# A change to a kernel

A Trainium2 kernel in raw Bass. Each change is traced through the code before it is run; then its result is given, and at the end why.

## The inputs

From the reference program:

~~~python
D_MODEL = 1024
BATCH = 1
SEQ = 512
DEPTH = 2
DEC_BATCH = 8
DEC_SEQ = 4
PAST_LEN = 2048
PAGE_SIZE = 128
N_AB = (DEPTH + 1) // 2
N_C = DEPTH // 2
CONV_W = D_MODEL // 2
CONV_K = 3
N_HEADS = 8
NOPE_DIM = 64
ROPE_DIM = 32
V_DIM = 64
KV_RANK = 256
Q_RANK = 384
ROPE_THETA = 10000.0
ATTN_SCALE = (NOPE_DIM + ROPE_DIM) ** -0.5
Q_BLOCK = 128
MIX_WIDTH_AB = CONV_W + N_HEADS * V_DIM
IN_AB = 3 * CONV_W + Q_RANK + KV_RANK + ROPE_DIM
CHUNK = 128
GMLP_WIDTH = D_MODEL
GMLP_GROUPS = 8
GMLP_GROUP_W = GMLP_WIDTH // GMLP_GROUPS
D_FF = 4 * D_MODEL
PLE_DIM = 256
EPS = 1e-6
kernel_name = 'hybrid_conv_mla_gmlp_decoder_step'
~~~

The reference program's inputs, by name, type and shape:

~~~text
x_prompt: float32 [1, 512, 1024]
x_sample: float32 [8, 4, 1024]
cache_ckv: float32 [1, 160, 128, 256]
cache_kpe: float32 [1, 160, 128, 32]
state_conv: float32 [1, 8, 2, 512]
page_table: int32 [8, 16]
p_prompt: float32 [2, 1, 512, 256]
p_sample: float32 [2, 8, 4, 256]
norm_mix: float32 [2, 1024]
w_in_ab: float32 [1, 1024, 2208]
conv_w: float32 [1, 3, 512]
q_norm: float32 [1, 384]
w_uq: float32 [1, 384, 768]
kv_norm: float32 [1, 256]
w_uk: float32 [1, 256, 8, 64]
w_uv: float32 [1, 256, 8, 64]
w_out_ab: float32 [1, 1024, 1024]
w_in_c: float32 [1, 1024, 2048]
v_norm: float32 [1, 1024]
w_s: float32 [1, 8, 128, 128]
b_s: float32 [1, 8, 128]
w_out_c: float32 [1, 1024, 1024]
norm_ffn: float32 [2, 1024]
w_ff1: float32 [2, 1024, 4096]
w_ff2: float32 [2, 4096, 1024]
norm_ple: float32 [2, 1024]
w_ple_gate: float32 [2, 1024, 1024]
w_ple: float32 [2, 256, 1024]
norm_f: float32 [1024]
~~~

## The kernel

This version passes the check below. Parts that the changes do not touch are left out, as marked.

~~~python
from contextlib import ExitStack
import numpy as np
import concourse.bass as bass
from concourse import mybir
P = 128
D = 1024
KD = D // P
TP, NB, TD = 512, 8, 4
TS = NB * TD
T = TP + TS
TH = T // 2
CW, H, NOPE, ROPE, VD, R, QR = 512, 8, 64, 32, 64, 256, 384
PAGE, NPG, POOL, PAST = 128, 16, 160, 2048
DFF, PLE = 4096, 256
EPS = 1e-6
SCALE = float(NOPE + ROPE) ** -0.5
UNIT = 2048
SLOTS = 4
U_INAB, N_INAB = 0, 9
U_OUTAB = U_INAB + N_INAB
U_FFN = [U_OUTAB + 4, 0]
U_PLE = [U_FFN[0] + 32, 0]
U_INC = U_PLE[0] + 5
U_OUTC = U_INC + 8
U_FFN[1] = U_OUTC + 4
U_PLE[1] = U_FFN[1] + 32
N_UNITS = U_PLE[1] + 5
T_N0 = 2
T_COL = [0, 1, 3, 4, 5, 6, 7, 10, 11, 21, 22, 23, 24, 25, 26, 27, 28, 29]
T_NQ, T_NKV = 8, 9
T_UQ = 12
T_QL = T_UQ + 8
# ... lines 33 to 50 stand in the diff
T_NF = T_GATE[1] + 8
H_OUTAB = 0
H_FFN = [8, 0]
H_GATE = [16, 0]
H_OUTC = 24
H_FFN[1] = 32
H_GATE[1] = 40
# ... lines 58 to 80 stand in the diff
def build(nc, a):
    F = mybir.dt.float32
    ACT = mybir.ActivationFunctionType
    ALU = mybir.AluOpType
    AX = mybir.AxisListType.X
    ctx = ExitStack()
    with ctx:
        def sb(name, shape, dt=F):
            return ctx.enter_context(nc.sbuf_tensor(name, shape, dt))
        def sem(name):
            return ctx.enter_context(nc.semaphore(name))
        h = sb("h", [P, KD, T])
        A = sb("A", [P, KD, T])
        B = sb("B", [P, KD, T])
        XIN, HID = (A, B), (B, A)
        ring = sb("ring", [P, SLOTS, UNIT])
        rbuf = sb("rbuf", [P, 2, T])
        sq = sb("sq", [P, 2, T])
        ssum = sb("ssum", [P, T])
        rstd = sb("rstd", [P, T])
        arena = sb("arena", [P, 27432])
        stage = arena[:, 0:9792].rearrange("p (c t) -> p c t", c=18)
        attw = arena[:, 9792:16192]
        S = arena[:, 16192:26432]
        gains = sb("gains", [P, 84])
        ones = sb("ones", [P, P])
        ident = sb("ident", [P, P])
# ... lines 108 to 111 left out
        psum = ctx.enter_context(nc.psum_tensor("psum", [P, 8, 512], F))
        gain = lambda n, k: gains[:, 8 * n + k:8 * n + k + 1]
# ... lines 114 to 127 left out
        PW = PAST + 32
# ... lines 129 to 146 left out
        vn = arena[:, 26432:26472]
# ... lines 148 to 152 left out
        bias = attw[:, 1280:2560].rearrange("p (g t) -> p g t", g=8)
        wsM = attw[:, 2560:3584].rearrange("p (g t) -> p g t", g=8)
        wsSM = attw[0:32, 3584:3840].rearrange("p (g t) -> p g t", g=8)
        v_slot = lambda s: s % 8 if s % 8 < 6 else s % 2
        v_use = lambda s: (0 if s < 6 else 1 if s < 8 else 2 if s < 10 else 1 if s < 14 else 3)
        v_buf = lambda i: vring[:, i, :, :] if i < 2 else ring[:, (i - 1) % SLOTS, :].rearrange("p (b n) -> p b n", b=4)
        UPS = TP + 2
        ups = lambda c, o, n: up[:, c % 2, UPS:UPS + 48].rearrange("p (b t) -> p b t", b=NB)[:, :, o:o + n]
        tok = lambda x: x.rearrange("p (b t) -> p b t", b=NB)
        rope = B
# ... lines 163 to 180 stand in the diff
        halves = lambda x: x.rearrange("p (a t) -> p a t", a=2)
        pv = lambda t: slot(t)[:, :, 0:TH]
        w_loaded = [sem(f"w_loaded{i}") for i in range(SLOTS)]
# ... lines 184 to 195 left out
        psum_full = sem("psum_full")
        psum_free = sem("psum_free")
        x_ready = sem("x_ready")
        sq_ready = sem("sq_ready")
        sum_step = sem("sum_step")
# ... lines 201 to 203 left out
        h_done = sem("h_done")
        hid_ready = sem("hid_ready")
        act_x = sem("act_x")
# ... lines 207 to 218 left out
        k_scored = sem("k_scored")
# ... lines 220 to 225 left out
        v_used = sem("v_used")
# ... lines 227 to 232 left out
        sy_ready = sem("sy_ready")
        prod = sem("prod")
        wsum_ready = sem("wsum_ready")
        xt_ready = sem("xt_ready")
        ht_ready = sem("ht_ready")
# ... lines 238 to 243 stand in the diff
        c12_ready = sem("c12_ready")
        relu_done = sem("relu_done")
        hid11_ready = sem("hid11_ready")
        hid12_ready = sem("hid12_ready")
        hid2_ready = sem("hid2_ready")
        scale_ready = sem("scale_ready")
        stored = sem("stored")
        block = ctx.enter_context(nc.Block())
# ... lines 252 to 263 stand in the diff
            xT = a["xT"].rearrange("(k p) t -> p k t", p=P)
            for i in range(4):
                sp.dma_start(h[:, 2 * i:2 * i + 2, :], xT[:, 2 * i:2 * i + 2, :]).then_inc(x_loaded[i], 16)
# ... lines 267 to 269 left out
            sp.dma_start(ident[:], a["ident"]).then_inc(c_loaded, 16)
# ... lines 271 to 351 left out
        def _(pe):
            def free(t):
                if t >= 4:
                    pe.wait_ge(psum_free, t - 3 if t >= T_OUTAB else t - 2)
            def ones_tile(t, chunks):
                free(t)
                for n, c in enumerate(chunks):
                    for i in range(2):
                        last = pe.matmul(slot(t)[:, i, 0:TH], ones[:], c[:, TH * i:TH * i + TH],
                                         start=n == 0, stop=n == len(chunks) - 1)
                last.then_inc(psum_full, 1)
            def tile(t, lhs, x, ks, x_sem=None, x_base=0, q=None, q_tiles=0, q_x=0):
# ... lines 364 to 367 left out
                for k in range(ks):
                    if x_sem is not None:
                        pe.wait_ge(x_sem, x_base + k + 1 if q is None or not q_x else q * q_x + (x_base + k + 1))
                    for i in range(2):
                        w = lhs(k)
                        last = pe.matmul(slot(t)[0:w.shape[-1], i, 0:TH], w, x[:, k, TH * i:TH * i + TH],
# ... lines 374 to 376 left out
            def unit_tiles(u, t, n, x, x_sem, x_base, q=None, q_x=0):
                if q is None:
                    pe.wait_ge(w_loaded[u % SLOTS], 16 * (u // SLOTS + 1))
                else:
                    pe.wait_ge(w_loaded[u % SLOTS], q * 32 + 16 * (u // SLOTS + 1))
                w = ring[:, u % SLOTS, :].rearrange("p (k m) -> p k m", k=KD)
                for j in range(n):
                    tile(t + j, lambda k: w[:, k, j * P:(j + 1) * P], x, KD, x_sem, x_base, q, 16, q_x)
            def product(g, n, lhs, x, x_sem, x_at):
                if 7 * g + n >= BANKS:
                    gb, nb = divmod(7 * g + n - BANKS, 7)
                    if nb == P1:
                        pe.wait_ge(p1_read, gb + 1)
                    else:
                        pe.wait_ge(dve_read, 6 * gb + READ.index(nb) + 1)
                for c in range(4):
                    if x_sem is not None:
# ... lines 394 to 424 stand in the diff
            def ple(l):
                u = U_PLE[l]
                pe.wait_ge(pemb_loaded, 16 * (l + 1))
                pe.wait_ge(w_loaded[u % SLOTS], 16 * (u // SLOTS + 1))
# ... lines 429 to 435 stand in the diff
                for j in range(4):
                    unit_tiles(u + 1 + j, T_GATE[l] + 2 * j, 2, XIN[l], x_ready, 8 * (2 + 3 * l))
            def in_ab(n):
                u = n // 2
                if n % 2 == 0:
                    pe.wait_ge(w_loaded[u % SLOTS], 16 * (u // SLOTS + 1))
# ... lines 442 to 568 left out
            for n in range(NPR + 2):
# ... lines 570 to 586 left out
                if n >= 2:
# ... lines 588 to 591 left out
                    for j in range(i + 1):
                        last = pe.matmul(yb, vtok[:, j, hd * VD:(hd + 1) * VD],
# ... lines 594 to 597 left out
            for hd in range(H):
                for c in range(2):
                    last = pe.matmul(psum[64 * (hd % 2):64 * (hd % 2) + 64, 4, 32 * (hd // 2):32 * (hd // 2) + 32],
                                     wuv[:, c, hd * VD:(hd + 1) * VD], ol[:, c, :, hd, :],
                                     start=c == 0, stop=c == 1)
            last.then_inc(sy_full, 1)
# ... lines 604 to 646 stand in the diff
            ones_tile(T_NF, [ssum[:, :]])
        @block.scalar
        def _(act):
            def norm_chunk(n, h_base, X, m):
                if h_base is not None:
                    act.wait_ge(h_done, h_base + m + 1)
                act.activation(X[:, m, :], h[:, m, :], ACT.Copy, scale=gain(n, m)).then_inc(x_ready, 1)
                if 8 * n + m >= 2:
                    act.wait_ge(sum_step, 8 * n + m - 1)
                act.activation(sq[:, m % 2, :], h[:, m, :], ACT.Square).then_inc(sq_ready, 1)
            def norm_in(n, h_base, last_reader, X):
                if last_reader:
                    act.wait_ge(psum_full, last_reader)
                for m in range(KD):
                    norm_chunk(n, h_base, X, m)
            def root(n, x):
                act.wait_ge(var_ready, n + 1)
                act.activation(x, x, ACT.Sqrt).then_inc(root_done, 1)
            def copy_p1(g):
                act.wait_ge(prod, done(g, P1))
                if g >= 2:
                    act.wait_ge(dve_read, 6 * (g - 2) + READ.index(P6) + 1)
                act.activation(p1_of(g), bank(g, P1), ACT.Copy).then_inc(p1_read, 1)
            def up_group(l, g, f, j):
                act.wait_ge(c11_ready, f + 1)
                act.activation(c11_of(f), c11_of(f), ACT.Relu).then_inc(relu_done, 1)
                act.wait_ge(relu_done, 2 * f + 1)
                act.activation(HID[l][:, 2 * j, N1], c11_of(f), ACT.Square).then_inc(hid11_ready, 1)
                act.wait_ge(c12_ready, f + 1)
                act.activation(c12_of(f), c12_of(f), ACT.Relu).then_inc(relu_done, 1)
                act.wait_ge(relu_done, 2 * f + 2)
                act.activation(HID[l][:, 2 * j, N2], c12_of(f), ACT.Square).then_inc(hid12_ready, 1)
# ... lines 679 to 693 stand in the diff
                        act.wait_ge(psum_free, T_GATE[l] + m + 1)
                        act.activation(rbuf[:, m % 2, :], rbuf[:, m % 2, :], ACT.Sigmoid).then_inc(act_x, 1)
                    if m:
                        norm_chunk(3 + 3 * l, H_GATE[l], HID[l], m - 1)
# ... lines 698 to 741 left out
            for n in range(NPR + 1):
                if n < NPR:
# ... lines 744 to 747 left out
                    act.activation(Pp[:, n % 2, 0:(i + 1) * P], psum[:, n % 2, 0:(i + 1) * P], ACT.Exp,
                                   bias=small[:, 8 + n % 2:9 + n % 2], scale=SCALE,
                                   accum_out=small[:, 12 + n % 2:13 + n % 2]).then_inc(pexp, 1)
                paged(n)
                if n >= 1:
                    m = n - 1
                    i = m % 4
                    act.wait_ge(pt_full, m + 1)
                    if m >= 2:
# ... lines 757 to 782 stand in the diff
            root(7, rstd[:])
        @block.vector
        def _(dve):
            full = lambda t: dve.wait_ge(psum_full, t + 1)
            chain = sem("dve_chain")
            links = [0]
            def link(ins):
                links[0] += 1
                ins.then_inc(chain, 1)
                dve.wait_ge(chain, links[0])
            def sum_sq(n, m):
                dve.wait_ge(sq_ready, 8 * n + m + 1)
                if m:
                    dve.wait_ge(sum_step, 8 * n + m)
                    dve.tensor_tensor(ssum[:], ssum[:], sq[:, m % 2, :], ALU.add).then_inc(sum_step, 1)
                else:
                    dve.tensor_copy(ssum[:], sq[:, 0, :]).then_inc(sum_step, 1)
            def norm_root(n, t, x, width):
                full(t)
                dve.tensor_scalar(halves(x), pv(t), 1.0 / width, EPS, ALU.mult, ALU.add).then_inc(var_ready, 1)
                dve.wait_ge(var_ready, n + 1)
                dve.nop().then_inc(psum_free, 1)
# ... lines 805 to 829 stand in the diff
                        dve.wait_ge(prod, done(g - 2, P4))
                    link(dve.tensor_tensor(wsum(g, 1), quarter(u, 1, 0), quarter(u, 1, 1), ALU.add))
                    link(dve.tensor_tensor(wsum(g, 2), wsum(g, 1), quarter(u, 0, 0), ALU.subtract))
                else:
                    dve.tensor_tensor(wsum(g, 3), quarter(u, 0, 0), quarter(u, 1, 0), ALU.subtract)
                    link(dve.tensor_tensor(wsum(g, 4), quarter(u, 0, 1), wsum(g, 2), ALU.subtract))
                    dve.nop().then_inc(wsum_ready, 1)
            def token_sums(X, XS, c, ready):
                link(dve.tensor_tensor(XS[:, 0, c, :], X[:, 2 * c, N2], X[:, 2 * c, N1], ALU.subtract))
                link(dve.tensor_tensor(XS[:, 1, c, :], X[:, 2 * c + 1, N2], XS[:, 0, c, :], ALU.subtract))
                dve.tensor_tensor(XS[:, 3, c, :], X[:, 2 * c + 1, N1], XS[:, 1, c, :], ALU.subtract)
                link(dve.tensor_tensor(XS[:, 2, c, :], X[:, 2 * c + 1, N2], X[:, 2 * c, N2], ALU.subtract))
                dve.nop().then_inc(ready, 1)
            def add_up(out, g, n, more, freed=True):
                ins = dve.tensor_tensor(out, bank(g, n), more, ALU.add)
                if freed:
                    ins.then_inc(dve_read, 1)
# ... lines 847 to 877 stand in the diff
                    link(dve.scalar_tensor_tensor(X[:, 2 * j + 1, half], c2, 0.0, c2, ALU.max, ALU.mult))
                    dve.nop().then_inc(hid2_ready, 1)
                if f >= 2:
                    dve.wait_ge(hid12_ready, f - 1)
                combine(g, c11_of(f), c12_of(f), lambda: dve.nop().then_inc(c11_ready, 1),
# ... lines 883 to 895 stand in the diff
                dve.tensor_scalar(halves(rstd[:]), pv(t), 1.0 / D, EPS, ALU.mult, ALU.add).then_inc(scale_ready, 1)
                dve.wait_ge(scale_ready, 2 * l + 1)
                dve.nop().then_inc(psum_free, 1)
                dve.reciprocal(rstd[:], rstd[:]).then_inc(scale_ready, 1)
                dve.wait_ge(scale_ready, 2 * l + 2)
# ... lines 901 to 910 stand in the diff
                            if j:
                                sum_sq(n, 2 * j - 2)
                                sum_sq(n, 2 * j - 1)
                sum_sq(n, 6)
                sum_sq(n, 7)
            def ple(l, n_root, n):
# ... lines 917 to 920 left out
                for m in range(9):
                    if m < 8:
                        t = T_GATE[l] + m
                        full(t)
                        dve.tensor_tensor(halves(rbuf[:, m % 2, :]), pv(t), halves(rstd[:]), ALU.mult)\
# ... lines 926 to 937 stand in the diff
                sum_sq(0, m)
            norm_root(0, T_N0, rstd[:], D)
            def scaled(n, out):
                full(T_COL[n])
                dve.tensor_tensor(halves(out), pv(T_COL[n]), halves(rstd[:]), ALU.mult).then_inc(psum_free, 1)
# ... lines 943 to 1081 left out
            for n in range(NPR + 3):
# ... lines 1083 to 1092 left out
                if 1 <= n < NPR + 1:
# ... lines 1094 to 1097 left out
                    dve.tensor_scalar(Pp[:, m % 2, 0:(i + 1) * P], Pp[:, m % 2, 0:(i + 1) * P],
                                      small[:, 16 + m % 2:17 + m % 2], None, ALU.mult).then_inc(pnorm, 1)
                paged(n)
                if n >= 3:
                    m = n - 3
                    hd, i = divmod(m, 4)
# ... lines 1104 to 1118 stand in the diff
                    dve.wait_ge(vsum_step, m)
                    dve.tensor_tensor(ssum[:], ssum[:], sq[:, m % 2, :], ALU.add).then_inc(vsum_step, 1)
                else:
                    dve.tensor_copy(ssum[:], sq[:, 0, :]).then_inc(vsum_step, 1)
            def spatial_masks():
                dve.wait_ge(spw_loaded, 48)
                for g in range(8):
                    link(dve.tensor_tensor(wsM[:, g, :], wsT[:, g, :], tri, ALU.mult))
# ... lines 1127 to 1135 stand in the diff
                dve.wait_ge(root_done, 6)
# ... lines 1137 to 1185 stand in the diff
            dve.wait_ge(x_ready, 56)
            for m in range(8):
                dve.tensor_tensor(A[:, m, :], A[:, m, :], rstd[:], ALU.mult).then_inc(dve_x, 1)
OUTS = {"yT": (D, T), "ckvT": (R, T), "kpeT": (ROPE, T), "convp": (P, 4, 2), "convs": (P, 4, NB, 2), "vT": (D, TS)}
# ... lines 1190 to 1256 left out
        "bias": np.concatenate([n["b_s"][0], np.tile(n["b_s"][0][:, :TD], (1, NB))], 1).reshape(1, -1),
# ... lines 1258 to 1276 left out
~~~

## The check

Each version is built for the chip and then run in the instruction-level simulator with its race detector on. The run must end, and the outputs must be finite and agree with the reference within bounds. A version can fail by a data race, a semaphore race, a deadlock, NaN or inf, wrong values, a read of memory that it has not written, or a refusal by the build. The simulator fills memory that was never written with NaN and refuses most reads of bytes that still belong to an earlier tile.

## Change 1, to the kernel above

~~~diff
--- before.py
+++ after.py
@@ -33,18 +33,20 @@
 T_UK = 30
 T_UV = T_UK + 4
 T_OUTAB = T_UV + 4
-T_N1 = T_OUTAB + 8
+T_N1 = T_OUTAB
 T_PP = [T_N1 + 1, 0]
 T_NP = [T_PP[0] + 8, 0]
 T_GATE = [T_NP[0] + 1, 0]
 T_N3 = T_GATE[0] + 8
-T_INC = T_N3 + 1
-GMLP = [(k, g) for k, g in zip("vvvvvvvvunututmutmtumtmutmtumtmmu",
-                               [0, 1, 2, 3, 4, 5, 6, 7, 0, 0, 1, 0, 2, 1, 0, 3, 2, 1, 3, 4, 2, 4, 3, 5, 5, 4, 6, 6,
-                                5, 7, 6, 7, 7])]
-T_G = {kg: T_INC + i for i, kg in enumerate(GMLP)}
-T_OUTC = T_INC + len(GMLP)
-T_N4 = T_OUTC + 8
+T_SP = T_N3 + 1
+SPATIAL = {("u", 0, 3): ["n0"], ("u", 0, 5): ["t0"], ("u", 0, 6): ["t1"],
+           ("u", 1, 0): ["T0"], ("u", 1, 1): ["t2"], ("u", 1, 2): ["T1"], ("u", 1, 3): ["M0"], ("u", 1, 4): ["m0"],
+           ("u", 1, 5): ["m1"], ("u", 1, 6): ["t3"],
+           ("u", 2, 0): ["t4"], ("u", 2, 1): ["t5"], ("u", 2, 2): ["m2"], ("u", 2, 3): ["m3"], ("u", 2, 4): ["t6"],
+           ("u", 2, 5): ["t7"],
+           ("u", 3, 0): ["m4"], ("u", 3, 1): ["m5"], ("u", 3, 3): ["m6"], ("u", 3, 5): ["m7"]}
+T_G = {name: T_SP + i for i, name in enumerate(sum(SPATIAL.values(), []))}
+T_N4 = T_SP + len(T_G)
 T_PP[1] = T_N4 + 1
 T_NP[1] = T_PP[1] + 8
 T_GATE[1] = T_NP[1] + 1
@@ -58,23 +60,32 @@
 NPR = H * 4
 ORDER = P1, P3, P2, P6, P5, P7, P4 = range(7)
 READ = [P2, P6, P3, P7, P5, P4]
-GROUPS = 32
 BANKS = 6
+G_OUTAB = 0
+G_FFN = [G_OUTAB + 4, 0]
+G_INC = G_FFN[0] + 32
+G_OUTC = G_INC + 8
+G_FFN[1] = G_OUTC + 4
+def unit_of(g):
+    return U_OUTAB + g if g < G_INC else U_INC + g - G_INC
+def group_of(u):
+    if U_OUTAB <= u < U_PLE[0]:
+        return G_OUTAB + u - U_OUTAB
+    if U_INC <= u < U_PLE[1]:
+        return G_INC + u - U_INC
 def done(g, product):
     return 7 * g + product + 1
 def slot_of(t):
     if t < T_OUTAB:
         return 2 if t == T_N0 else (0, 1, 3)[(t - (t > T_N0)) % 3]
+    if t == T_N3:
+        return 3
     for l in (1, 0):
         if t >= T_PP[l] - 1:
             return (t - (T_PP[l] - 1) + 3) % 4 if t == T_PP[l] - 1 else (t - T_PP[l] + 3) % 4
-    return (t - T_OUTAB) % 4
 def tiles_through(u):
     for first, tile, per in ((U_PLE[1] + 1, T_GATE[1], 2), (U_PLE[1], T_PP[1], 8),
-                             (U_OUTC, T_OUTC, 2), (U_INC, None, 2), (U_PLE[0] + 1, T_GATE[0], 2),
-                             (U_PLE[0], T_PP[0], 8), (U_OUTAB, T_OUTAB, 2)):
-        if u >= first and tile is None:
-            return T_G["vu"[(u - first) // 4], 2 * ((u - first) % 4) + 1] + 1
+                             (U_PLE[0] + 1, T_GATE[0], 2), (U_PLE[0], T_PP[0], 8)):
         if u >= first:
             return tile + per * (u - first + 1)
     return T_COL[2 * u + 1] + 1
@@ -163,18 +174,21 @@
         stat = lambda g, i, n=1: small[:, 32 + 24 * g + i:32 + 24 * g + i + n]
         Pp = rbuf
         pp = stage
-        v = S[:, 0:KD * T].rearrange("p (k t) -> p k t", k=KD)
-        vtk = S[:, 4352:4352 + 4096].rearrange("p (i n) -> p i n", i=4)
-        vts = S[0:32, 8448:8448 + 1024]
+        v = arena[:, 0:KD * T].rearrange("p (k t) -> p k t", k=KD)
+        vtk = lambda g: arena[:, (13632 if g < 4 else 20960) + 512 * g:][:, 0:512].rearrange("p (i n) -> p i n", i=4)
+        vts = arena[0:32, 8704:9728].rearrange("p (g n) -> p g n", g=8)
+        smix = arena[:, 26728:26984].rearrange("p (g t) -> p g t", g=8)
         pemb = S[:, 8448 + 512:8448 + 512 + 2 * T].rearrange("p (k t) -> p k t", k=2)
         quarter = lambda u, i, j: ring[:, u % SLOTS, :].rearrange("p (c j i m) -> p c j i m", c=4, j=2, i=2)[:, :, j, i, :]
-        wsum = lambda g, n: S[:, 2048 * (g % 2):2048 * (g % 2) + 2048].rearrange("p (n c m) -> p n c m", n=4, c=4)[:, n - 1]
+        wsum = lambda g, n: S[:, 2048 * (1 - g % 2):2048 * (1 - g % 2) + 2048].rearrange("p (n c m) -> p n c m", n=4, c=4)[:, n - 1]
         work = lambda n: S[:, 4096 + TH * n:4096 + TH * n + TH]
+        c22_of, c21_of = (lambda j: rbuf[:, j % 2, N1]), (lambda j: rbuf[:, j % 2, N2])
         p1_of, c11_of, c12_of = (lambda g: work(g % 2)), (lambda g: work(2 + g % 2)), (lambda g: work(4 + g % 2))
         u2, u3, u4, c2 = work(6), work(7), work(8), work(9)
         stage_f = stage[:, :, :].rearrange("p c t -> p (c t)")
-        XT = stage_f[:, 0:16 * TH].rearrange("p (n c t) -> p n c t", n=4, c=4)
-        HT = stage_f[:, 16 * TH:32 * TH].rearrange("p (n c t) -> p n c t", n=4, c=4)
+        sums = [stage_f[:, 16 * TH * i:16 * TH * i + 16 * TH].rearrange("p (n c t) -> p n c t", n=4, c=4) for i in range(2)]
+        XT, HT = (sums[0], sums[1]), (sums[1], sums[0])
+        XT_AB, XT_IN, XT_OUT = sums[1], sums[1], sums[0]
         bank = lambda g, n: psum[:, (7 * g + n) % BANKS, 0:TH]
         N1, N2 = slice(0, TH), slice(TH, T)
         slot = lambda t: psum[:, 2 * slot_of(t):2 * slot_of(t) + 2, :]
@@ -238,6 +252,7 @@
         vsq_ready = sem("vsq_ready")
         vsum_step = sem("vsum_step")
         mix_ready = sem("mix_ready")
+        quarter_ready = sem("quarter_ready")
         p1_read = sem("p1_read")
         dve_read = sem("dve_read")
         c11_ready = sem("c11_ready")
@@ -252,12 +267,10 @@
         @block.sync
         def _(sp):
             def unit(u):
-                for l in range(2):
-                    if U_FFN[l] <= u - SLOTS < U_PLE[l]:
-                        sp.wait_ge(prod, done(GROUPS * l + u - SLOTS - U_FFN[l], P4))
-                        break
-                else:
-                    if u >= SLOTS:
+                if u >= SLOTS:
+                    if group_of(u - SLOTS) is not None:
+                        sp.wait_ge(prod, done(group_of(u - SLOTS), P4))
+                    else:
                         sp.wait_ge(psum_full, tiles_through(u - SLOTS))
                 sp.dma_start(ring[:, u % SLOTS, :], a["weights"][u]).then_inc(w_loaded[u % SLOTS], 16)
             sp.dma_start(gains[:], a["gains"]).then_inc(gains_loaded, 16)
@@ -394,31 +407,38 @@
                         pe.wait_ge(x_sem, x_at(c))
                     end = pe.matmul(bank(g, n), lhs[:, c, :], x(c), start=c == 0, stop=c == 3)
                 end.then_inc(prod, 1)
-            def group(g, u, X, XS, x1, x2, x2_at, xs, xs_at):
+            def group(g, X, XS, x1, x2, x2_at, xs_at, xs=None, behind=None):
+                u = unit_of(g)
                 pe.wait_ge(w_loaded[u % SLOTS], 16 * (u // SLOTS + 1))
+                behind = behind or (lambda n: None)
                 product(g, P1, quarter(u, 0, 0), lambda c: X[:, 2 * c, N1], *x1)
+                behind(0)
                 pe.wait_ge(wsum_ready, g + 1)
                 product(g, P3, wsum(g, 4), lambda c: X[:, 2 * c + 1, N2], x2, lambda c: x2_at(c, 0))
+                behind(1)
                 product(g, P2, quarter(u, 0, 1), lambda c: X[:, 2 * c + 1, N1], x2, lambda c: x2_at(c, 1))
-                product(g, P6, wsum(g, 2), lambda c: XS[:, 1, c, :], xs, xs_at)
+                behind(2)
+                product(g, P6, wsum(g, 2), lambda c: XS[:, 1, c, :], xs or xt_ready, xs_at)
+                behind(3)
                 product(g, P5, wsum(g, 1), lambda c: XS[:, 0, c, :], None, None)
+                behind(4)
                 product(g, P7, wsum(g, 3), lambda c: XS[:, 2, c, :], None, None)
+                behind(5)
                 product(g, P4, quarter(u, 1, 1), lambda c: XS[:, 3, c, :], None, None)
+                behind(6)
             def ffn(l):
-                pe.wait_ge(psum_free, T_PP[l] - 1)
                 for q in range(4):
                     for j in range(4):
-                        g = GROUPS * l + 8 * q + j
-                        group(g, U_FFN[l] + 8 * q + j, XIN[l], XT, (x_ready, lambda c: 8 * (1 + 3 * l) + 2 * c + 2),
-                              None, lambda c, n: None, xt_ready, lambda c: 4 * l + c + 1)
+                        group(G_FFN[l] + 8 * q + j, XIN[l], XT[l], (x_ready, lambda c: 8 * (1 + 3 * l) + 2 * c + 2),
+                              None, lambda c, n: None, lambda c: 4 + 12 * l + c + 1)
                         if q == 0 and j == 0:
                             pe.wait_ge(sum_step, 8 * (2 + 3 * l))
+                            pe.wait_ge(psum_free, T_PP[l] - 1)
                             ones_tile(T_PP[l] - 1, [ssum[:, :]])
                     for j in range(4):
-                        g = GROUPS * l + 8 * q + 4 + j
                         f = 16 * l + 4 * q
-                        group(g, U_FFN[l] + 8 * q + 4 + j, HID[l], HT, (hid11_ready, lambda c: f + c + 1),
-                              hid2_ready, lambda c, n: 2 * (f + c) + 1 + n, ht_ready, lambda c: f + c + 1)
+                        group(G_FFN[l] + 8 * q + 4 + j, HID[l], HT[l], (hid11_ready, lambda c: f + c + 1),
+                              hid2_ready, lambda c, n: 2 * (f + c) + 1 + n, lambda c: f + c + 1, ht_ready)
             def banks_read(g, n):
                 pe.wait_ge(p1_read, g + 1)
                 pe.wait_ge(dve_read, 6 * g + n + 1)
@@ -429,7 +449,7 @@
                 w = ring[:, u % SLOTS, :].rearrange("p (k m) -> p k m", k=2)
                 for m in range(8):
                     if m == 1:
-                        banks_read(GROUPS * (l + 1) - 1, READ.index(P4))
+                        banks_read(G_FFN[l] + 31, READ.index(P4))
                     tile(T_PP[l] + m, lambda k: w[:, k, m * P:(m + 1) * P], pemb, 2)
                 pe.wait_ge(sum_step, 8 * (3 + 3 * l))
                 ones_tile(T_NP[l], [ssum[:, :]])
@@ -604,43 +624,54 @@
             pe.wait_ge(sy_ready, 1)
             pe.wait_ge(y_free, NPR)
             for j in range(4):
-                unit_tiles(U_OUTAB + j, T_OUTAB + 2 * j, 2, B, None, 0)
+                group(G_OUTAB + j, B, XT_AB, (None, None), None, lambda c, n: None, lambda c: c + 1)
             ffn(0)
             ple(0)
-            pe.wait_ge(sum_step, 32)
-            ones_tile(T_N3, [ssum[:, :]])
-            for kind, g in GMLP:
-                t = T_G[kind, g]
-                if kind in "uv":
-                    u = U_INC + g // 2 + 4 * (kind == "u")
-                    if g % 2 == 0:
-                        pe.wait_ge(w_loaded[u % SLOTS], 16 * (u // SLOTS + 1))
-                    w = ring[:, u % SLOTS, :].rearrange("p (k m) -> p k m", k=KD)
-                    tile(t, lambda k: w[:, k, (g % 2) * P:(g % 2 + 1) * P], XIN[1], KD, x_ready, 24)
-                elif kind == "n":
-                    free(t)
+            def spatial(name):
+                kind, g, t = name[0], int(name[1]), T_G[name]
+                bk = 6 + (t - T_SP) % 2
+                pe.wait_ge(psum_free, max(t - 1, T_SP))
+                if kind == "n":
                     pe.wait_ge(vsum_step, 8)
                     for i in range(5):
                         n = P if i < 4 else TS
-                        pe.matmul(slot(t)[0:n, 0, 4 * i:4 * i + 4], ssum[:, P * i:P * i + n], ones[:, 0:4],
+                        pe.matmul(psum[0:n, bk, 4 * i:4 * i + 4], ssum[:, P * i:P * i + n], ones[:, 0:4],
                                   start=True, stop=True)
-                    pe.matmul(slot(t)[:, 1, 0:TS], ones[:], ssum[:, TP:T], start=True, stop=True)\
-                      .then_inc(psum_full, 1)
+                    last = pe.matmul(psum[:, bk, 64:64 + TS], ones[:], ssum[:, TP:T], start=True, stop=True)
                 elif kind == "t":
-                    free(t)
                     for i in range(4):
-                        pe.transpose(slot(t)[:, 0, i * P:(i + 1) * P], v[:, g, i * P:(i + 1) * P], ident[:])
-                    pe.transpose(slot(t)[0:32, 1, 0:P], v[:, g, TP:T], ident[:]).then_inc(psum_full, 1)
+                        last = pe.transpose(psum[:, bk, i * P:(i + 1) * P], v[:, g, i * P:(i + 1) * P], ident[:])
+                elif kind == "T":
+                    for i in range(4):
+                        last = pe.transpose(psum[0:32, bk, i * P:(i + 1) * P], v[:, 4 * g + i, TP:T], ident[:])
+                elif kind == "m":
+                    pe.wait_ge(psum_free, T_G[f"t{g}"] + 1)
+                    for i in range(4):
+                        last = pe.matmul(psum[:, bk, i * P:(i + 1) * P], vtk(g)[:, i, :], wsM[:, g, :],
+                                         start=True, stop=True)
                 else:
-                    free(t)
-                    pe.wait_ge(psum_free, T_G["t", g] + 1)
-                    for i in range(4):
-                        pe.matmul(slot(t)[:, 0, i * P:(i + 1) * P], vtk[:, i, g * P:(g + 1) * P], wsM[:, g, :],
-                                  start=True, stop=True)
-                    pe.matmul(slot(t)[:, 1, 0:32], vts[:, g * P:(g + 1) * P], wsSM[:, g, :],
-                              start=True, stop=True).then_inc(psum_full, 1)
+                    pe.wait_ge(psum_free, T_G["T1"] + 1)
+                    for i in range(8):
+                        last = pe.matmul(psum[:, bk, 32 * i:32 * i + 32], vts[:, i, :], wsSM[:, i, :],
+                                         start=True, stop=True)
+                last.then_inc(psum_full, 1)
+            def after_inc(j):
+                def behind(n):
+                    if j == 0 and n == 1:
+                        pe.wait_ge(sum_step, 32)
+                        pe.wait_ge(psum_free, T_N3)
+                        ones_tile(T_N3, [ssum[:, :]])
+                    if j >= 4:
+                        for name in SPATIAL.get(("u", j - 4, n), []):
+                            spatial(name)
+                return behind
+            pe.wait_ge(psum_free, T_GATE[0] + 7)
+            for j in range(8):
+                group(G_INC + j, XIN[1], XT_IN, (x_ready, lambda c: 24 + 2 * c + 2), None, lambda c, n: None,
+                      lambda c: 8 + c + 1, behind=after_inc(j))
             for j in range(4):
-                unit_tiles(U_OUTC + j, T_OUTC + 2 * j, 2, HID[1], mix_ready, 0)
+                group(G_OUTC + j, HID[1], XT_OUT, (mix_ready, lambda c: 2 * c + 2), None, lambda c, n: None,
+                      lambda c: 12 + c + 1)
             ffn(1)
             ple(1)
             pe.wait_ge(sum_step, 56)
@@ -679,15 +710,23 @@
             def hidden(l):
                 for q in range(4):
                     for j in range(4):
-                        copy_p1(GROUPS * l + 8 * q + j)
-                        up_group(l, GROUPS * l + 8 * q + j, 16 * l + 4 * q + j, j)
+                        copy_p1(G_FFN[l] + 8 * q + j)
+                        up_group(l, G_FFN[l] + 8 * q + j, 16 * l + 4 * q + j, j)
                     for j in range(4):
-                        copy_p1(GROUPS * l + 8 * q + 4 + j)
+                        copy_p1(G_FFN[l] + 8 * q + 4 + j)
                         if q == 3 and j:
                             norm_chunk(2 + 3 * l, H_FFN[l], XIN[l], 2 * j - 2)
                             norm_chunk(2 + 3 * l, H_FFN[l], XIN[l], 2 * j - 1)
                 norm_chunk(2 + 3 * l, H_FFN[l], XIN[l], 6)
                 norm_chunk(2 + 3 * l, H_FFN[l], XIN[l], 7)
+            def project(g, n, h_base, X):
+                for j in range(4):
+                    copy_p1(g + j)
+                    if j:
+                        norm_chunk(n, h_base, X, 2 * j - 2)
+                        norm_chunk(n, h_base, X, 2 * j - 1)
+                norm_chunk(n, h_base, X, 6)
+                norm_chunk(n, h_base, X, 7)
             def gates(l):
                 for m in range(9):
                     if m < 8:
@@ -757,26 +796,34 @@
                         act.wait_ge(y_full, m - 1)
                     act.activation(PTp[:, m % 2, 0:(i + 1) * P], psum[:, 2 + m % 2, 0:(i + 1) * P], ACT.Copy)\
                        .then_inc(pt_ready, 1)
-            norm_in(1, H_OUTAB, None, XIN[0])
+            project(G_OUTAB, 1, H_OUTAB, XIN[0])
             hidden(0)
             root(3, rstd[:])
             gates(0)
-            root(4, rstd[:])
-            gelus = 0
-            for kind, g in GMLP:
-                if kind in "uv":
-                    act.wait_ge(psum_free, T_G[kind, g] + 1)
-                    act.activation(v[:, g, :] if kind == "v" else stage[:, 8 + g, :], rbuf[:, gelus % 2, :], ACT.Gelu)\
-                       .then_inc(act_x, 1)
-                    gelus += 1
-                if kind == "v":
-                    act.wait_ge(act_x, 5 + 8 + gelus)
-                    if g >= 2:
-                        act.wait_ge(vsum_step, g - 1)
-                    act.activation(sq[:, g % 2, :], v[:, g, :], ACT.Square).then_inc(vsq_ready, 1)
-                if kind == "n":
+            def gelu(j, n):
+                act.wait_ge(quarter_ready, 4 * j + n + 1)
+                src = (c11_of(G_INC + j), c12_of(G_INC + j), c22_of(j), c21_of(j))[n]
+                dst = v if j < 4 else A
+                act.activation(dst[:, 2 * (j % 4) + n // 2, (N1, N2, N2, N1)[n]], src, ACT.Gelu).then_inc(act_x, 1)
+            for j in range(8):
+                copy_p1(G_INC + j)
+                if j == 0:
+                    root(4, rstd[:])
+                gelu(j, 0)
+                if j == 4:
                     root(5, vn)
-            norm_in(4, H_OUTC, None, XIN[1])
+                gelu(j, 1)
+                for half in range(2):
+                    if half:
+                        gelu(j, 2)
+                        gelu(j, 3)
+                    if j < 4:
+                        m = 2 * j + half
+                        act.wait_ge(act_x, 5 + 8 + 4 * j + 2 * half + 2)
+                        if m >= 2:
+                            act.wait_ge(vsum_step, m - 1)
+                        act.activation(sq[:, m % 2, :], v[:, m, :], ACT.Square).then_inc(vsq_ready, 1)
+            project(G_OUTC, 4, H_OUTC, XIN[1])
             hidden(1)
             root(6, rstd[:])
             gates(1)
@@ -805,25 +852,8 @@
                 dve.wait_ge(root_done, n + 1)
                 dve.reciprocal(x, x).then_inc(rstd_done, 1)
                 dve.wait_ge(rstd_done, n + 1)
-            def add_h(t0, base, n, l):
-                for m in range(8):
-                    full(t0 + m)
-                    if base + m >= 8:
-                        dve.wait_ge(h_done, base + m - 7)
-                    dve.tensor_tensor(halves(h[:, m, :]), pv(t0 + m), halves(h[:, m, :]), ALU.add)\
-                       .then_inc(h_done, 1)
-                    dve.wait_ge(h_done, base + m + 1)
-                    dve.nop().then_inc(psum_free, 1)
-                    if m:
-                        sum_sq(n, m - 1)
-                        if m % 2 == 0:
-                            dve.wait_ge(x_ready, 8 * (1 + 3 * l) + m)
-                            token_sums(XIN[l], XT, m // 2 - 1, xt_ready)
-                dve.wait_ge(x_ready, 8 * (1 + 3 * l) + 8)
-                token_sums(XIN[l], XT, 3, xt_ready)
-                sum_sq(n, 7)
             def weight_sums(g, part):
-                u = U_FFN[g // GROUPS] + g % GROUPS
+                u = unit_of(g)
                 if part == 0:
                     dve.wait_ge(w_loaded[u % SLOTS], 16 * (u // SLOTS + 1))
                     if g >= 2:
@@ -847,31 +877,39 @@
                     dve.wait_ge(dve_read, 6 * g + READ.index(n) + 1)
                 else:
                     link(ins)
-            def combine(g, c11, c12, take11, take12, take22, take21, mid=None):
-                nxt = g + 1 if g % GROUPS < GROUPS - 1 else None
+            def combine(g, c11, c12, take11, take12, take22, take21, mid=None, c22=None, c21=None, hook=None):
+                nxt = g + 1 if g + 1 not in (G_INC, G_FFN[1] + 32) else None
+                c22 = c2 if c22 is None else c22
+                c21 = c2 if c21 is None else c21
+                hook = hook or (lambda *ns: None)
                 if nxt is not None:
                     weight_sums(nxt, 0)
                 dve.wait_ge(p1_read, g + 1)
                 dve.wait_ge(prod, done(g, P2))
                 add_up(c11, g, P2, p1_of(g))
                 take11()
+                hook(0, 1, 2)
                 dve.wait_ge(prod, done(g, P6))
                 add_up(u2, g, P6, p1_of(g))
                 if nxt is not None:
                     weight_sums(nxt, 1)
+                hook(3)
                 dve.wait_ge(prod, done(g, P5))
                 add_up(u4, g, P5, u2, False)
                 add_up(c12, g, P3, u4)
                 take12()
+                hook(4)
                 dve.wait_ge(prod, done(g, P7))
                 add_up(u3, g, P7, u2)
-                add_up(c2, g, P5, u3)
+                add_up(c22, g, P5, u3)
                 take22()
                 if mid:
                     mid()
+                hook(5)
                 dve.wait_ge(prod, done(g, P4))
-                add_up(c2, g, P4, u3)
+                add_up(c21, g, P4, u3)
                 take21()
+                hook(6)
             def up_group(l, g, f, j, mid=None):
                 X = HID[l]
                 def square(half):
@@ -883,13 +921,31 @@
                         lambda: dve.nop().then_inc(c12_ready, 1), lambda: square(N2), lambda: square(N1), mid)
                 dve.wait_ge(hid11_ready, f + 1)
                 dve.wait_ge(hid12_ready, f + 1)
-                token_sums(X, HT, j, ht_ready)
+                token_sums(X, HT[l], j, ht_ready)
             def down_group(l, g, j):
                 def add(m, half, x):
                     link(dve.tensor_tensor(x, x, rstd[:, half], ALU.mult))
                     link(dve.tensor_tensor(h[:, m, half], h[:, m, half], x, ALU.add))
                 combine(g, c11_of(g), c12_of(g), lambda: add(2 * j, N1, c11_of(g)), lambda: add(2 * j, N2, c12_of(g)),
                         lambda: add(2 * j + 1, N2, c2), lambda: add(2 * j + 1, N1, c2))
+            def project(g, h_base, n, l):
+                def add(m, half, x):
+                    link(dve.tensor_tensor(h[:, m, half], h[:, m, half], x, ALU.add))
+                for j in range(4):
+                    k = g + j
+                    combine(k, c11_of(k), c12_of(k), lambda: add(2 * j, N1, c11_of(k)),
+                            lambda: add(2 * j, N2, c12_of(k)), lambda: add(2 * j + 1, N2, c2),
+                            lambda: add(2 * j + 1, N1, c2))
+                    dve.nop().then_inc(h_done, 2)
+                    if j:
+                        sum_sq(n, 2 * j - 2)
+                        sum_sq(n, 2 * j - 1)
+                        dve.wait_ge(x_ready, 8 * (1 + 3 * l) + 2 * j)
+                        token_sums(XIN[l], XT[l], j - 1, xt_ready)
+                dve.wait_ge(x_ready, 8 * (1 + 3 * l) + 8)
+                token_sums(XIN[l], XT[l], 3, xt_ready)
+                sum_sq(n, 6)
+                sum_sq(n, 7)
             def scale(l):
                 t = T_PP[l] - 1
                 full(t)
@@ -901,10 +957,10 @@
             def ffn(l, n):
                 for q in range(4):
                     for j in range(4):
-                        g = GROUPS * l + 8 * q + j
+                        g = G_FFN[l] + 8 * q + j
                         up_group(l, g, 16 * l + 4 * q + j, j, (lambda: scale(l)) if q == 0 and j == 2 else None)
                     for j in range(4):
-                        g = GROUPS * l + 8 * q + 4 + j
+                        g = G_FFN[l] + 8 * q + 4 + j
                         down_group(l, g, j)
                         if q == 3:
                             dve.nop().then_inc(h_done, 2)
@@ -926,12 +982,20 @@
                            .then_inc(psum_free, 1)
                     if m:
                         k = m - 1
-                        dve.wait_ge(act_x, (5 if l == 0 else 5 + 8 + 16) + k + 1)
+                        dve.wait_ge(act_x, (5 if l == 0 else 5 + 8 + 32) + k + 1)
                         dve.wait_ge(h_done, H_GATE[l] + k - 7)
                         link(dve.tensor_tensor(pp[:, k, :], pp[:, k, :], rbuf[:, k % 2, :], ALU.mult))
                         dve.tensor_tensor(h[:, k, :], h[:, k, :], pp[:, k, :], ALU.add).then_inc(h_done, 1)
                         if k:
                             sum_sq(n, k - 1)
+                        if l == 0 and k in (2, 4, 6):
+                            dve.wait_ge(x_ready, 24 + k)
+                            token_sums(XIN[1], XT_IN, k // 2 - 1, xt_ready)
+                if l == 0:
+                    weight_sums(G_INC, 0)
+                    weight_sums(G_INC, 1)
+                    dve.wait_ge(x_ready, 32)
+                    token_sums(XIN[1], XT_IN, 3, xt_ready)
                 sum_sq(n, 7)
             dve.wait_ge(consts, 2)
             for m in range(8):
@@ -1104,15 +1168,21 @@
                     r = slice(64 * (hd % 2), 64 * (hd % 2) + 64)
                     dve.wait_ge(y_full, m + 1)
                     dve.tensor_copy(B[r, 4 + hd // 2, i * P:(i + 1) * P], psum[r, 6 + m % 2, 0:P]).then_inc(y_free, 1)
+            dve.wait_ge(k_scored, 16)
+            weight_sums(G_OUTAB, 0)
+            weight_sums(G_OUTAB, 1)
+            dve.wait_ge(v_used, 16)
+            token_sums(B, XT_AB, 0, xt_ready)
+            token_sums(B, XT_AB, 1, xt_ready)
             dve.wait_ge(sy_full, 1)
             dve.tensor_copy(B[:, 4:8, TP:T], psum[:, 4, 0:128].rearrange("p (c r) -> p c r", c=4)).then_inc(sy_ready, 1)
             dve.wait_ge(stored, 64)
-            weight_sums(0, 0)
-            weight_sums(0, 1)
-            add_h(T_OUTAB, H_OUTAB, 1, 0)
+            dve.wait_ge(sy_ready, 1)
+            token_sums(B, XT_AB, 2, xt_ready)
+            token_sums(B, XT_AB, 3, xt_ready)
+            project(G_OUTAB, H_OUTAB, 1, 0)
             ffn(0, 2)
             ple(0, 3, 3)
-            norm_root(4, T_N3, rstd[:], D)
             def vsum(m):
                 dve.wait_ge(vsq_ready, m + 1)
                 if m:
@@ -1127,9 +1197,10 @@
                     link(dve.tensor_tensor(wsSM[:, g, :], wsS[:, g, :], bmask, ALU.mult))
             def v_norm(t):
                 link(dve.memset(vn, 1.0))
-                link(dve.tensor_scalar(vn[:, 0:4], slot(t)[:, 0, 0:16:4], 1.0 / D, EPS, ALU.mult, ALU.add))
-                link(dve.tensor_scalar(vn[0:TS, 4:5], slot(t)[0:TS, 0, 16:17], 1.0 / D, EPS, ALU.mult, ALU.add))
-                dve.tensor_scalar(vn[:, 8:40], slot(t)[:, 1, 0:TS], 1.0 / D, EPS, ALU.mult, ALU.add)\
+                bk = 6 + (t - T_SP) % 2
+                link(dve.tensor_scalar(vn[:, 0:4], psum[:, bk, 0:16:4], 1.0 / D, EPS, ALU.mult, ALU.add))
+                link(dve.tensor_scalar(vn[0:TS, 4:5], psum[0:TS, bk, 16:17], 1.0 / D, EPS, ALU.mult, ALU.add))
+                dve.tensor_scalar(vn[:, 8:40], psum[:, bk, 64:64 + TS], 1.0 / D, EPS, ALU.mult, ALU.add)\
                    .then_inc(var_ready, 1)
                 dve.wait_ge(var_ready, 6)
                 dve.nop().then_inc(psum_free, 1)
@@ -1137,49 +1208,73 @@
                 dve.reciprocal(vn, vn).then_inc(rstd_done, 1)
                 dve.wait_ge(rstd_done, 6)
             def gated(g):
-                dve.wait_ge(act_x, 5 + 8 + 8 + g + 1)
-                dve.tensor_tensor(A[:, g, :], A[:, g, :], stage[:, 8 + g, :], ALU.mult).then_inc(mix_ready, 1)
-            scaled_in = 0
-            for kind, g in GMLP:
-                t = T_G[kind, g]
+                dve.wait_ge(act_x, 5 + 8 + 16 + 4 * (g // 2) + 2 * (g % 2) + 2)
+                dve.tensor_tensor(A[:, g, :], A[:, g, :], sq[:, g % 2, :], ALU.mult).then_inc(mix_ready, 1)
+                dve.wait_ge(mix_ready, g + 1)
+            def spatial(name):
+                kind, g, t = name[0], int(name[1]), T_G[name]
                 full(t)
-                if kind in "uv":
-                    if scaled_in >= 2:
-                        dve.wait_ge(act_x, 5 + 8 + scaled_in - 1)
-                    dve.tensor_tensor(halves(rbuf[:, scaled_in % 2, :]), pv(t), halves(rstd[:]), ALU.mult)\
-                       .then_inc(psum_free, 1)
-                    scaled_in += 1
-                    if kind == "v" and g:
-                        vsum(g - 1)
-                    if kind == "v" and g == 3:
-                        spatial_masks()
-                    if kind == "u" and g == 0:
-                        vsum(7)
-                    if kind == "u" and g == 7:
-                        gated(7)
-                elif kind == "n":
+                bk = 6 + (t - T_SP) % 2
+                turned = psum[:, bk, :].rearrange("p (i n) -> p i n", i=4)
+                if kind == "n":
                     v_norm(t)
                 elif kind == "t":
-                    link(dve.tensor_tensor(vtk[:, :, g * P:(g + 1) * P], slot(t)[:, 0, :].rearrange("p (i n) -> p i n", i=4),
-                                           vn[:, 0:4].unsqueeze(2).broadcast_to([P, 4, P]), ALU.mult))
-                    link(dve.tensor_scalar(vts[:, g * P:(g + 1) * P], slot(t)[0:32, 1, 0:P], vn[0:32, 4:5], None, ALU.mult))
-                    dve.nop().then_inc(psum_free, 1)
+                    dve.tensor_tensor(vtk(g), turned, vn[:, 0:4].unsqueeze(2).broadcast_to([P, 4, P]), ALU.mult)\
+                       .then_inc(psum_free, 1)
                     link(dve.scalar_tensor_tensor(vo[:, g, :], v[:, g, TP:T], gain(7, g), vn[:, 8:40], ALU.mult, ALU.mult))
                     if g == 7:
                         dve.nop().then_inc(dve_x, 1)
+                elif kind == "T":
+                    dve.tensor_scalar(vts[:, 4 * g:4 * g + 4, :], turned[0:32], vn[0:32, 4:5], None, ALU.mult)\
+                       .then_inc(psum_free, 1)
+                elif kind == "M":
+                    dve.tensor_copy(smix, psum[:, bk, 0:256].rearrange("p (g t) -> p g t", g=8)).then_inc(psum_free, 1)
+                    dve.wait_ge(psum_free, t + 1)
                 else:
-                    link(dve.scalar_tensor_tensor(A[:, g, 0:TP].rearrange("p (i n) -> p i n", i=4),
-                                                  slot(t)[:, 0, :].rearrange("p (i n) -> p i n", i=4), gain(7, g),
-                                                  bias[:, g, 0:P].unsqueeze(1).broadcast_to([P, 4, P]), ALU.mult, ALU.add))
-                    link(dve.scalar_tensor_tensor(A[:, g, TP:T], slot(t)[:, 1, 0:32], gain(7, g), bias[:, g, P:P + 32],
+                    mixed = sq[:, g % 2, :]
+                    dve.scalar_tensor_tensor(mixed[:, 0:TP].rearrange("p (i n) -> p i n", i=4), turned, gain(7, g),
+                                             bias[:, g, 0:P].unsqueeze(1).broadcast_to([P, 4, P]), ALU.mult, ALU.add)\
+                       .then_inc(psum_free, 1)
+                    dve.wait_ge(psum_free, t + 1)
+                    link(dve.scalar_tensor_tensor(mixed[:, TP:T], smix[:, g, :], gain(7, g), bias[:, g, P:P + 32],
                                                   ALU.mult, ALU.add))
-                    dve.nop().then_inc(psum_free, 1)
-                    if g < 7:
+                    if g < 6:
                         gated(g)
+            def inc_group(j):
+                g = G_INC + j
+                c11, c12, c22, c21 = c11_of(g), c12_of(g), c22_of(j), c21_of(j)
+                def scaled_quarter(x, half):
+                    link(dve.tensor_tensor(x, x, rstd[:, half], ALU.mult))
+                    dve.nop().then_inc(quarter_ready, 1)
+                def hook(*ns):
+                    for n in ns:
+                        if 1 <= j <= 4 and n == 2:
+                            vsum(2 * j - 2)
+                            vsum(2 * j - 1)
+                        if j == 0 and n == 1:
+                            norm_root(4, T_N3, rstd[:], D)
+                        if j >= 4:
+                            for name in SPATIAL.get(("u", j - 4, n), []):
+                                spatial(name)
+                if j >= 2:
+                    dve.wait_ge(act_x, 5 + 8 + 4 * (j - 2) + 4)
+                first = (lambda: hook(1)) if j == 0 else None
+                combine(g, c11, c12, lambda: (first and first(), scaled_quarter(c11, N1)),
+                        lambda: scaled_quarter(c12, N2), lambda: scaled_quarter(c22, N2), lambda: scaled_quarter(c21, N1),
+                        c22=c22, c21=c21, hook=hook if j else None)
+            for j in range(8):
+                inc_group(j)
+                if j == 2:
+                    spatial_masks()
+                if j == 7:
+                    gated(6)
+                    token_sums(A, XT_OUT, 0, xt_ready)
+                    token_sums(A, XT_OUT, 1, xt_ready)
+                    token_sums(A, XT_OUT, 2, xt_ready)
+                    gated(7)
+                    token_sums(A, XT_OUT, 3, xt_ready)
             dve.wait_ge(stored, 80)
-            weight_sums(GROUPS, 0)
-            weight_sums(GROUPS, 1)
-            add_h(T_OUTC, H_OUTC, 4, 1)
+            project(G_OUTC, H_OUTC, 4, 1)
             ffn(1, 5)
             ple(1, 6, 6)
             norm_root(7, T_NF, rstd[:], D)
~~~

### Trace

1. Hunks in order.
 - Constants: the T_OUTAB, T_INC and T_OUTC tiles go; `T_N1 = T_OUTAB`; 20 spatial tiles follow T_N3; one group index covers OUTAB, FFN0, INC, OUTC and FFN1; `slot_of` changes and `tiles_through` shrinks.
 - Layout: `v`, `vtk` and `vts` move in arena and `smix` is new there; `wsum` parity flips; `c22_of`/`c21_of` go in rbuf; `sums[0..1]` alternate for XT/HT.
 - Semaphore `quarter_ready` is new.
 - Sync: ring reuse waits on `group_of`.
 - PE: `group` takes `behind`; OUTAB, INC and OUTC become 7-product groups; spatial tiles use banks 6 and 7.
 - ACT: `project` and `gelu` replace norm_in and the GMLP loop; the gelus raise act_x by 32.
 - DVE: `combine` gains hooks; `project`, `inc_group`, `spatial` and early sums are new.

2. Numbers. T_OUTAB = 38, so T_N1 = 38, T_PP[0] = 39, T_NP[0] = 47, T_GATE[0] = 48, T_N3 = 56, T_SP = 57. SPATIAL has 3+7+6+4 = 20 names: n0 57, t0 58, t1 59, T0 60, t2 61, T1 62, M0 63, m0 64, m1 65, t3 66, t4 67, t5 68, m2 69, m3 70, t6 71, t7 72, m4 73 to m7 76. T_N4 = 77. Groups: G_FFN[0] = 4, G_INC = 36, G_OUTC = 44, G_FFN[1] = 48. `unit_of(4)` = 13 = U_FFN[0], and `unit_of(44)` = U_INC + 8 = U_OUTC. These agree.

3. Ring. Unit U_INC waits for U_PLE[0]+1, whose group is None: `tiles_through` gives T_GATE+2. Unit U_INC+4 waits for group 36's P4. Unit 13 waits for group 0's P4. DVE's quarter reads end before `wsum_ready`, which P3 and hence P4 follow. Nothing is overwritten early.

4. PSUM. Do INC groups meet live gate tiles in banks 0 to 5? Before them stands `pe.wait_ge(psum_free, T_GATE[0] + 7)` = 55, freeing tiles through 54. Tile 55 is in slot (55-39+3)%4 = 3, banks 6 and 7. T_N3 takes slot 3 after `psum_free` 56. n0 then waits for 57. Every later spatial tile waits for t-1, which frees tile t-2 in the same bank. T_N4 waits for 77, so m7 is gone. Between the groups and the spatial tiles, PSUM's bank-collision rule in the Trainium skill is met, since the groups stay in banks 0 to 5.

5. Can PE and DVE block over the spatial tiles? DVE calls `hook(0, 1, 2)` only after P2 is done. In INC group 5, T0 is emitted after P1 and needs 59 (t0, freed in group 4); t2 after P3 needs 60 (t1, group 4's hook(6)); T1 after P2 needs 61, which DVE's T0 supplies once P2 is done. M0 after P6 needs T1 freed, 63, and DVE does that before it waits for P6. m0 needs 63; m1 needs 64, from hook(3); t3 needs 65, from hook(4). In group 6, m2 after P2 needs 68, t4 freed in the same hook; t7 needs 71, m3 from hook(3). In group 7, m6 needs 74, from hook(0). No cycle is left.

6. n0 in group 4 needs `vsum_step` 8. DVE runs vsum(6) and vsum(7) at n == 2, before P6. They need vsq_ready 8, which ACT gives at the end of its j = 3 pass, before copy_p1(40). ACT's square m = 2 needs vsum_step 1, from group 1's hook. v_norm raises var_ready 6 in hook(3); ACT reaches `root(5, vn)` after gelu(4,0), whose quarter is already out, and before gelu(4,1), which comes later. At j = 0, `first` calls norm_root, whose tile PE emits before P2. DVE takes P2 first, so it is there, and ACT's root(4) follows only copy_p1. This clears too.

7. act_x. The base is 5+8 = 13; gelu (j,n) makes it 14+4j+n. `gated(0)` waits for 31 = gelu (4,1); gated(5) for 29+8+4 = 41, all of j = 6, at j = 7; gated(7) for 45, everything. ple(1) uses 45. rbuf and c11 reuse at j waits for 13+4(j-2)+4. OUTC overwrites c11 after gated(7), hence after all gelus.

8. xt_ready. AB gives 1 to 4, FFN0 5 to 8 (`4 + 12 * l + c + 1`), INC 9 to 12, OUT 13 to 16, FFN1 17 to 20. The order on DVE is the same.

9. Sums buffers. AB reads sums[1] while XT[0] = sums[0] is filled. HT[0] = sums[1] follows P4 of group 3. ple(0)'s pp covers arena 0:4352 = sums[0], and XT_IN is sums[1]. `v` takes sums[0] after pp is consumed: gelu waits on quarter_ready, which comes after ple(0) on DVE. XT_OUT overwrites v after t7 and the T tiles have been read. XT[1] = sums[1] replaces XT_IN after P4 of group 43. HT[1] = sums[0], and ple(1)'s pp comes after the last P4. No overlap is live.

10. Arena addresses. vts 8704:9728 lies past sums[1], which ends at 8704. vtk 0 to 3 are 13632:15680, right after wsSM, whose end is 9792+3840 = 13632. vtk 4 to 7 are 23008:25056; work(9) ends at 16192+6816 = 23008 and pemb starts at 25152. smix follows vn at 26728:26984. The neighbours' definitions are left out, but the masks are consumed at j = 2 and smix is written at j = 5.

11. sq holds `mixed`: m6 fills sq[0], gated(6) is deferred, m7 fills sq[1], so no clash. ACT writes sq again only after h_done of OUTC, raised later on DVE. A gets u gelus at j >= 4, long after the gates read A.

12. ple(0) sums: k = 2 waits for x_ready 26, chunks 0 and 1; ACT issues chunk 1 in its m = 2 pass, after h_done of 1. At the end x_ready 32 needs chunk 7; chunk 6's square wants sum_step 29, already reached. project: after group 1 DVE sums chunks 0 and 1, which ACT makes after copy_p1 of group 1. Its last x_ready wait needs sum_step 8n+5, given by sums 4 and 5. All run.

13. Start of OUTAB. DVE now writes wsum(0) at S[2048:4096] and XT_AB chunks 0 and 1 before `dve.wait_ge(stored, 64)`, and ACT's copy_p1(0) writes S[4096:4368] after P1, which rests on sy_ready, not on stored. Does a store or attention read still use those bytes? New waits precede the DVE writes, `k_scored` 16 those of wsum(0) and `v_used` 16 those of XT_AB, and PE's P1 follows all y and sy work. The definitions of the attention buffers and stores are left out, so this stays open. Reading B[4:8] on DVE follows `sy_ready` 1, a later completion on the FIFO queue.

14. Operands. T0 transposes [128,32] into psum[0:32]; M0 multiplies [32,128] by [32,32] into 32 columns. Each spatial matmul starts its own columns and none accumulates. DVE takes one PSUM input per instruction.

15. Weighing: the printed lines show no fault. The riskiest new access is the early OUTAB writing of XT_AB and p1 into attention space, closed as far as visible by `dve.wait_ge(v_used, 16)` and `pe.wait_ge(y_free, NPR)`; a race there is the remaining risk. The forecast is a pass.

Verdict before the run: it passes the check (chance of passing: 72 in 100).

### Result

The version passed the check.

## Why change 1 passed

A near version deadlocked:

~~~text
DeadlockException: Deadlock detected!
simulate(): machine quiescent with 49 timeline(s) still parked — deadlock:
  core 0 I-1119: parked on SemWait { wait: SyncWait { sync_type: semaphore, id: 165, ant_name: Some("prod"), wait_mode: sem_ge_imm, wait_value: Some(287), wait_reg: None }, receive_overhead_ns: 0 }
  core 0 I-11452: parked on SemWait { wait: SyncWait { sync_type: semaphore, id: 127, ant_name: Some("psum_full"), wait_mode: sem_ge_imm, wait_value: Some(58), wait_reg: None }, receive_overhead_ns: 7 }
[cut]
~~~

From that version to this one:

~~~diff
--- before.py
+++ after.py
@@ -1249,4 +1249,7 @@
                 def hook(*ns):
                     for n in ns:
+                        if 1 <= j <= 4 and n == 2:
+                            vsum(2 * j - 2)
+                            vsum(2 * j - 1)
                         if j == 0 and n == 1:
                             norm_root(4, T_N3, rstd[:], D)
@@ -1262,11 +1265,6 @@
             for j in range(8):
                 inc_group(j)
-                if 1 <= j <= 4:
-                    vsum(2 * j - 2)
-                    vsum(2 * j - 1)
                 if j == 2:
                     spatial_masks()
-                if j == 6:
-                    pass
                 if j == 7:
                     gated(6)
~~~

The place most easily broken is tile n0 in INC group 4. On PE, `("u", 0, 3): ["n0"]` runs behind P6 and does `pe.wait_ge(vsum_step, 8)`. On DVE, `hook(3)` of the same group calls `full(t)` with t = 57, that is psum_full 58. DVE executes in order, so vsum(6) and vsum(7) must stand before that wait. `if 1 <= j <= 4 and n == 2:` puts them in `hook(0, 1, 2)`, right after P2. They wait for up to vsq_ready 8, which ACT raises with its squares in its j = 3 pass from quarters already delivered.

The near version called both after `inc_group(j)`. At j = 4, vsum_step then stood at 6. PE waited for 8 before n0, and DVE waited inside the group for n0. The message shows it: I-11452 is parked on psum_full 58, likely DVE's `full` for n0. I-1119 is parked on prod 287 = 7·40 + 6 + 1, P4 of group 40, likely sync's ring reuse; PE cannot issue that product past n0. The pair is inferred, as the message names no engine.

The deciding rule comes from the code: an in-order engine must issue the increment before it waits on work that needs it.

The trace in hindsight. The forecast was right. Step 6 decided it: it set vsum_step 8 against "DVE runs vsum(6) and vsum(7) at n == 2, before P6" and followed vsq_ready 8 back to ACT's j = 3 pass. That is exactly the order the near version lacked. The closing step, however, ranked the early OUTAB writes as riskiest instead of this one.

Recounted: n0 is tile 57, T_N4 is 77, gated(5) waits for 41 and gated(7) for 45.

Step 13 rested on left-out attention buffers and stores, and step 10 partly on left-out neighbours. The run settles both doubts for the simulator's race detector; on a chip they are not run.

To carry over. When work is hooked into the middle of a group on two in-order engines, check for each hooked wait that every increment its producer needs from the waiting engine is issued earlier in that engine's own stream, not after the group returns.
